# A change to a kernel

A Trainium2 kernel in raw Bass. Each change is traced through the code before it is run; then its result is given, and at the end why.

## The inputs

From the reference program:

~~~python
D_MODEL = 1024
BATCH = 1
SEQ = 512
DEPTH = 2
NORM_EPS = 1e-6
N_BUCKETS = 32
MAX_DISTANCE = 128
N_ATTN_HEADS = 8
SSM_HEADS = 8
SSM_HEAD_DIM = 64
SSM_D_INNER = SSM_HEADS * SSM_HEAD_DIM
SSM_GROUPS = 2
SSM_STATE = 128
SSM_CONV = 4
SSM_CHUNK = 128
SSM_CONV_CH = SSM_D_INNER + 2 * SSM_GROUPS * SSM_STATE
DSA_HEADS = N_ATTN_HEADS
DSA_HEAD_DIM = 64
IDX_HEADS = 4
IDX_DIM = 64
DSA_TOPK = 256
DSA_Q_BLOCK = 128
EVEN_SPLITS = (SSM_D_INNER, SSM_CONV_CH, SSM_HEADS, DSA_HEADS * DSA_HEAD_DIM, DSA_HEAD_DIM, DSA_HEAD_DIM, IDX_HEADS * IDX_DIM, IDX_DIM, IDX_HEADS)
EVEN_COLS = sum(EVEN_SPLITS)
EVEN_MIX = SSM_D_INNER + DSA_HEADS * DSA_HEAD_DIM
NSA_HEADS = N_ATTN_HEADS
NSA_KV_GROUPS = 2
NSA_HEAD_DIM = 128
NSA_KV_DIM = NSA_KV_GROUPS * NSA_HEAD_DIM
CMP_BLOCK = 32
CMP_STRIDE = 16
SEL_BLOCK = 64
SEL_TOPN = 16
WINDOW = 512
NSA_Q_BLOCK = 32
ODD_SPLITS = (NSA_HEADS * NSA_HEAD_DIM,) + (NSA_KV_DIM,) * 6 + (3 * NSA_HEADS,)
ODD_COLS = sum(ODD_SPLITS)
~~~

The reference program's inputs, by name, type and shape:

~~~text
x: float32 [1, 512, 1024]
rel_bias: float32 [32, 8]
attn_norm: float32 [2, 1024]
ffn_norm: float32 [2, 1024]
even_w_in: float32 [1, 1024, 2508]
even_conv_w: float32 [1, 4, 1024]
even_conv_b: float32 [1, 1024]
even_dt_bias: float32 [1, 8]
even_a_log: float32 [1, 8]
even_d_skip: float32 [1, 8]
even_ssm_norm: float32 [1, 512]
even_q_norm: float32 [1, 64]
even_k_norm: float32 [1, 64]
even_w_out: float32 [1, 1024, 1024]
odd_w_in: float32 [1, 1024, 2584]
odd_q_norm: float32 [1, 128]
odd_kc_norm: float32 [1, 128]
odd_ks_norm: float32 [1, 128]
odd_kw_norm: float32 [1, 128]
odd_cmp_pos_k: float32 [1, 32, 128]
odd_cmp_pos_v: float32 [1, 32, 128]
odd_cmp_k_w1: float32 [1, 4096, 128]
odd_cmp_k_w2: float32 [1, 128, 128]
odd_cmp_v_w1: float32 [1, 4096, 128]
odd_cmp_v_w2: float32 [1, 128, 128]
odd_w_out: float32 [1, 1024, 1024]
moe_router_group: float32 [2, 1024, 4]
moe_router_expert: float32 [2, 4, 1024, 8]
moe_w_gate: float32 [2, 32, 1024, 512]
moe_w_up: float32 [2, 32, 1024, 512]
moe_w_down: float32 [2, 32, 512, 1024]
~~~

## The kernel

This version passes the check below. Parts that the changes do not touch are left out, as marked.

~~~python
from contextlib import ExitStack, contextmanager
import numpy as np
import concourse.bass as bass
from concourse import mybir
F32 = mybir.dt.float32
BF16 = mybir.dt.bfloat16
I32 = mybir.dt.int32
ALU = mybir.AluOpType
ACT = mybir.ActivationFunctionType
AX = mybir.AxisListType
P = 128
SEQ, DM = 512, 1024
NT = SEQ // P
KD = DM // P
EPS = 1e-6
NEG = -1e30
CLAMP = 1e20
TAKEN = -3e38
NB, HEADS = 32, 8
BIAS_W = 2 * SEQ
TW = SEQ + P * (NT - 1)
# ... lines 22 to 38 left out
OG, OD = 2, 128
# ... lines 40 to 47 left out
MG, EPG = 4, 8
NE = MG * EPG
FF = 512
NA = 2 * SEQ
CAP = 64
NX = (NA - 1) // (CAP + 1)
NBLK = NE + NX
ROWS = NBLK * CAP
NR = MG + NE
FH = FF // 2
EW = 2 * KD * FF + (FF // P) * DM
RING = 3
# ... lines 60 to 62 left out
O_X = RING * EW
O_HT = O_X + NT * DM
# ... lines 65 to 76 left out
def wait_apart(eng, *waits):
    waits = [(sem, value if isinstance(value, int) else eng.to_reg(value)) for sem, value in waits]
    if not isinstance(waits[0][1], int):
        eng.wait_ge(waits[0][0], 1)
    for sem, value in waits:
        eng.wait_ge(sem, value)
class Chain:
    def __init__(self, eng, sem):
        self.eng, self.sem, self.n, self.term = eng, sem, 0, None
# ... lines 86 to 92 left out
    def loose(self, ins):
        self.n += 1
        ins.then_inc(self.sem, 1)
    def enter(self, i, per_trip):
        self.term, self.start, self.per = i * per_trip, self.n, per_trip
# ... lines 98 to 100 left out
COUNTS_ON = {
# ... lines 102 to 106 left out
    "hid_c": ("decay", 8), "kcT": ("z_silu", 4), "kc_ms": ("y_ms", 4), "kc_n": ("dA", 1), "kc_raw": ("a_exp", 1),
    "kc_rstd": ("y_rstd", 4), "kc_ss": ("acum", 1), "kc_turned": ("acum_mm", 1), "ok_n": ("mt", 8),
    "ok_out": ("tok_out", 8), "ok_turned": ("tok_turned", 8), "oq_n": ("qn", 4), "oq_out": ("qk_out", 6),
# ... lines 110 to 116 stand in the diff
class Env:
    def __init__(self, nc, ctx):
        self.nc, self.ctx, self.sems = nc, ctx, {}
    def sb(self, name, shape, dt=F32):
        return self.ctx.enter_context(self.nc.sbuf_tensor(name, shape, dt))
# ... lines 122 to 131 left out
def build(nc, ins, out):
    ctx = ExitStack()
    with ctx:
        ctx.enter_context(nc.allow_non_contiguous_dma(reason="small parameters, channels onto partitions"))
        env = Env(nc, ctx)
        sb, S = env.sb, env.s
        dram = lambda name, shape: nc.dram_tensor(name, shape, F32, kind="Internal").ap()
        arena = sb("arena", [P, ARENA])
        bank = [ctx.enter_context(nc.psum_tensor(f"bank{n}", [P, 512], F32)) for n in range(8)]
        def at(off, *dims):
# ... lines 142 to 148 stand in the diff
        tri = sb("tri", [P, P])
        onesb = sb("onesb", [P, P], BF16)
        tri_strict = sb("tri_strict", [P, P], BF16)
        score_base = sb("score_base", [P, SEQ])
        minus1 = sb("minus1", [P, 3])
        nhalf = sb("nhalf", [P, 36])
        iota32 = sb("iota32", [P, NE])
# ... lines 156 to 161 stand in the diff
        xt = at(O_X, NT, DM)
        hT = at(O_HT, KD, SEQ)
        rows = at(O_ROWS, NT, DM)
# ... lines 165 to 173 left out
        def norm_pool(pool, tag):
            for i in range(NT):
# ... lines 176 to 178 left out
                nc.gpsimd.tensor_scalar(s_, s_, 1.0 / DM, EPS, ALU.mult, ALU.add).then_inc(S("norm_ms"), 1)
# ... lines 180 to 189 left out
        def turn_pe(pe, tag, src, ready, then=None):
# ... lines 191 to 205 left out
        def turn_evac(eng, tag, dst, i, half):
# ... lines 207 to 209 left out
            ins_ = nc.vector.tensor_copy(d, b) if half else nc.scalar.activation(d, b, ACT.Copy)
            ins_.then_inc(S(f"turn_out{half}"), 1)
# ... lines 212 to 218 left out
        class Attention:
# ... lines 220 to 239 left out
            def pe(self, pe):
                if self.first:
                    pe.sem_inc(self.sem("tr"), 4)
                    pe.sem_inc(self.sem("pv"), 2)
# ... lines 244 to 280 left out
            def act(self, act):
                if self.first:
                    act.sem_inc(self.sem("pt"), 2)
                with self.loop(act) as (it, v):
                    for t in range(self.U + 2):
                        if t >= 2:
# ... lines 287 to 292 left out
                            nc.scalar.activation(self.pT[0:w, t % 2, 0:nk, :], split(bank[2 + t % 2][0:w, 0:nk * P], nk, P),
                                                 ACT.Copy).then_inc(self.sem("pt"), 1)
# ... lines 295 to 306 left out
            def dve(self, dve, link):
                if self.first:
                    dve.sem_inc(self.sem("lg"), 4)
                    dve.sem_inc(self.sem("o"), O_FIRST)
                with self.loop(dve, link) as (it, v):
                    for t in range(self.U + 5):
                        if t < self.U:
# ... lines 314 to 317 left out
                            first = i == 0 and b == 0
                            wait_apart(dve, (self.sem("qk"), n + 1), (self.sem("tr"), n + 1),
                                       *([(self.sem("biases"), self.staged(it, s))] if first else []))
                            ins_ = nc.vector.tensor_tensor_reduce(
                                out=self.p[:, t % 4, 0:L], in0=score_bank[t % 4][:, 0:L], in1=br["bias"](self.biases[s]),
                                scale=-1.0, scalar=3e38, op0=ALU.add, op1=ALU.min, accum_out=negm)
                            if br.get("clamp"):
                                link(ins_)
                                ins_ = nc.vector.tensor_scalar(negm, negm, CLAMP, None, ALU.min)
                            ins_.then_inc(self.sem("lg"), 1)
# ... lines 328 to 334 left out
            def stage(self, act, it, s):
                wait_apart(act, (self.sem("o"), self.m0 + (it - 1) * M + (s + 1) * NT + O_FIRST))
                nc.scalar.activation(self.queries[s], self.q_of(it, s), ACT.Copy).then_inc(self.sem("queries"), 1)
# ... lines 338 to 388 left out
        selm = split(arena[:, e0:e0 + NT * SEQ // 2].bitcast(BF16), NT, SEQ); e0 += NT * SEQ // 2
# ... lines 390 to 469 left out
        def load_bias(sp, done):
            src = bass.AP(bias_row_d.tensor, 0, [[1, P], [BIAS_W, HEADS], [1, TW]])
            sp.dma_start(T, src).then_inc(S(done), 16)
        def even_pe(pe):
# ... lines 474 to 603 left out
            pe.wait_ge(S("selm"), NT - 1)
# ... lines 605 to 610 left out
        def even_act(act):
# ... lines 612 to 614 left out
            for half in range(2):
                act.wait_ge(S("bias_mm"), half + 1)
                nc.scalar.activation(brow[0:HEADS, half * 512:(half + 1) * 512], bank[4 + half][0:HEADS, :],
                                     ACT.Copy).then_inc(S("brow"), 1)
# ... lines 619 to 625 left out
            nc.scalar.activation(ikB[HD:P, :], bank[J_IK][HD:P, :], ACT.Copy).then_inc(S("ep_ev"), 1)
            ev(J_IW, iw[:], split(bank[J_IW][:, 0:NT * IH], NT, IH)).then_inc(S("ep_ev"), 1)
            turned(act, "n0")
            for u, (i, h) in enumerate(SC):
                L = (i + 1) * P
                act.wait_ge(S("ix_mm"), u + 1)
                if u >= 2:
                    act.wait_ge(S("ix_acc"), u - 1)
                nc.scalar.activation(relu[:, u % 2, 0:L], bank[4 + u % 2][:, 0:L], ACT.Relu,
                                     scale=float(ID * IH) ** -0.5).then_inc(S("ix_relu"), 1)
# ... lines 636 to 668 left out
            for i in range(NT):
                act.wait_ge(S("tok_turned"), 2 * i + 1)
                nc.scalar.activation(xtok[:, i, :], bank[4][:, :], ACT.Copy).then_inc(S("tok_out"), 1)
                act.wait_ge(S("tok_turned"), 2 * i + 2)
                nc.scalar.activation(btok[:, i, :], bank[5][:, 0:SG * SN], ACT.Copy).then_inc(S("tok_out"), 1)
# ... lines 674 to 677 left out
            for i in range(NT):
# ... lines 679 to 685 left out
                nc.scalar.activation(qrows[:, i, :], bank[4 + i % 2][:, :], ACT.Copy).then_inc(S("ep_ev"), 1)
# ... lines 687 to 694 left out
            nc.scalar.activation(kA[0:HD, :], bank[0][0:HD, :], ACT.Copy, scale=head_gain[0:HD, 1:2]).then_inc(S("qk_out"), 1)
            nc.scalar.activation(kB[HD:P, :], bank[0][HD:P, :], ACT.Copy, scale=head_gain[HD:P, 1:2]).then_inc(S("qk_out"), 1)
# ... lines 697 to 702 left out
            act.wait_ge(S("selm"), NT - 1)
            act.wait_ge(S("ix_mm"), len(SC))
# ... lines 705 to 708 left out
        def even_pool(pool):
            steps = 0
            def c(ins_):
                nonlocal steps
                steps += 1
                ins_.then_inc(S("pool_const"), 1)
            g_ = nc.gpsimd
            c(g_.memset(ident[:], 0.0)); c(g_.memset(ones[:], 1.0)); c(g_.memset(onesb[:], 1.0)); c(g_.memset(tri[:], 1.0))
            c(g_.memset(tri_strict[:], 1.0)); c(g_.memset(score_base[:], 0.0)); c(g_.memset(nhalf[:], -0.5))
            c(g_.memset(minus1[:], -1.0))
            c(g_.iota(iota32[:], [[1, NE]], base=0, channel_multiplier=0, allow_small_or_imprecise_dtypes=True))
# ... lines 720 to 725 stand in the diff
            c(g_.affine_select(out=tri[:], in_=tri[:], compare_op=ALU.is_ge, fill=0.0, base=0,
                               pattern=[[1, P]], channel_multiplier=-1))
            c(g_.affine_select(out=tri_strict[:], in_=tri_strict[:], compare_op=ALU.is_gt, fill=0.0, base=0,
                               pattern=[[1, P]], channel_multiplier=-1))
# ... lines 730 to 735 stand in the diff
            g_.memset(ikA, 0.0).then_inc(S("pads"), 1)
            g_.memset(ikB, 0.0).then_inc(S("pads"), 1)
            g_.memset(xbcT[:, :, 0:TAPS - 1], 0.0).then_inc(S("pads"), 1)
            g_.memset(kA, 0.0).then_inc(S("pads"), 1)
            g_.memset(kB, 0.0).then_inc(S("pads"), 1)
            norm_pool(pool, "n0")
            pool.wait_ge(S("par_in"), 16 * 12)
            g_.tensor_scalar(head_gain[:, 0:1], head_gain[:, 0:1], HD ** -0.5, None, ALU.mult).then_inc(S("hgain"), 1)
            sums = 0
            for c in range(CT):
                pool.wait_ge(S("taps"), TAPS * (c + 1))
                for k in range(1, TAPS):
                    ins_ = g_.tensor_tensor(xbcS[:, c, :], xbcS[:, c, :], tap[c % 2][:, k - 1, :], ALU.add)
                    if k < TAPS - 1:
                        sums += 1
                        ins_.then_inc(S("tap_sum"), 1)
                        pool.wait_ge(S("tap_sum"), sums)
                ins_.then_inc(S("conv"), 1)
            def head_norm(n, sums):
                pool.wait_ge(S("ssq"), n + 1)
                g_.tensor_scalar(sums, sums, 1.0 / HD, EPS, ALU.mult, ALU.add).then_inc(S("ssq_ms"), 1)
                pool.wait_ge(S("ssq_ms"), n + 1)
                half = split(nhalf[:, 0:sums.shape[1] * sums.shape[2]], sums.shape[1], sums.shape[2])
                g_.tensor_tensor(sums, sums, half, ALU.pow).then_inc(S("ssq_rstd"), 1)
            for i in range(NT):
                pool.wait_ge(S("y_sq"), 2 * i + 2)
                g_.tensor_scalar(ssg[:], ssg[:], 1.0 / (DI // SG), EPS, ALU.mult, ALU.add).then_inc(S("y_ms"), 1)
                pool.wait_ge(S("y_ms"), i + 1)
                g_.tensor_tensor(ssg[:], ssg[:], nhalf[:, 0:2], ALU.pow).then_inc(S("y_rstd"), 1)
# ... lines 765 to 769 left out
        def even_dve(dve, link):
# ... lines 771 to 775 left out
            for u, (i, h) in enumerate(SC):
# ... lines 777 to 779 left out
                v_.scalar_tensor_tensor(sc, relu[:, u % 2, 0:L], iw[:, i, h:h + 1],
                                        score_base[:, SEQ - L:] if h == 0 else sc, ALU.mult, ALU.add).then_inc(S("ix_acc"), 1)
                dve.wait_ge(S("ix_acc"), u + 1)
# ... lines 783 to 795 left out
            for i in range(1, NT):
# ... lines 797 to 802 left out
                v_.tensor_scalar(selm[:, i, 0:L], sc, TAKEN / 2, NEG, ALU.is_gt, ALU.mult).then_inc(S("selm"), 1)
            def key_sums():
                dve.wait_ge(S("sq"), 1)
                v_.tensor_reduce(ssq[:, :, HEADS:HEADS + 1], kjunk, AX.X, ALU.add).then_inc(S("ssq"), 1)
            def query_sums(i):
                dve.wait_ge(S("sq"), i + 2)
                v_.tensor_reduce(ssq[:, i, 0:HEADS], split(junk[:, i, :], HEADS, HD), AX.X, ALU.add).then_inc(S("ssq"), 1)
# ... lines 810 to 819 left out
            for i in range(NT):
# ... lines 821 to 826 left out
                for g in range(SG):
                    for h in range(4):
                        hh = 4 * g + h
                        ins_ = v_.tensor_scalar(seg[:, g, h, :], bank[6 + g][:, h * P:(h + 1) * P],
                                                acum[:, i, hh:hh + 1], 0.0, ALU.subtract, ALU.min)
                    ins_.then_inc(S("seg"), 1)
# ... lines 833 to 842 left out
                for g in range(SG):
                    dve.wait_ge(S("decay"), 2 * i + g + 1)
                    dve.wait_ge(S("cbm"), i + 1)
                    v_.tensor_tensor(seg[:, g], seg[:, g], cbm[:, g:g + 1, :].broadcast_to((P, 4, P)), ALU.mult).then_inc(S("mt"), 1)
# ... lines 847 to 853 left out
                if i < NT - 1:
# ... lines 855 to 857 left out
                    else:
                        link(v_.tensor_tensor(split(state, SH, SD), split(state, SH, SD), heads_bc(cdecay[:], SD), ALU.mult))
                        v_.tensor_tensor(state, state, bank[2][:, :], ALU.add).then_inc(S("state"), 1)
# ... lines 861 to 870 left out
                for g in range(SG):
                    cs = slice(g * 256, (g + 1) * 256)
                    ins_ = v_.scalar_tensor_tensor(rows_m[:, 0, i, cs], y_t[:, cs], ssg[:, g:g + 1], ssm_gain[:, cs],
                                                   ALU.mult, ALU.mult)
                ins_.then_inc(S("ssm_row"), 1)
            query_sums(NT - 1)
            dve.wait_ge(S("ssq_rstd"), 1)
            for q in range(2):
                v_.tensor_tensor(krn[:, :, q * HD:(q + 1) * HD], kvd[:, :, 0:HD],
                                 ssq[:, :, HEADS:HEADS + 1].broadcast_to((P, NT, HD)), ALU.mult).then_inc(S("kn"), 1)
# ... lines 881 to 890 left out
        def loop_pairs(eng, link=None):
# ... lines 892 to 897 left out
        def flat(ap):
            return ap.rearrange("p a b -> p (a b)")
# ... lines 900 to 1046 left out
        def odd_act(act):
# ... lines 1048 to 1050 left out
            def ev(n, dst, src):
                act.wait_ge(S("op_mm"), past("op_mm") + n + 1)
                nc.scalar.activation(dst, src, ACT.Copy).then_inc(S("op_ev"), 1)
# ... lines 1054 to 1077 left out
            nc.scalar.activation(kc_rows, split(bank[4][0:NC, 0:OG * OD], OG, OD), ACT.Copy).then_inc(S("kc_raw"), 1)
            act.wait_ge(S("c_rows"), past("c_rows") + 2)
            nc.scalar.activation(vc, split(bank[5][0:NC, 0:OG * OD], OG, OD), ACT.Copy).then_inc(S("kc_raw"), 1)
            ev_queries(1)
            act.wait_ge(S("kc_turned"), past("kc_turned") + 1)
            nc.scalar.activation(kcT, split(bank[7][:, 0:OG * NC], OG, NC), ACT.Copy, scale=qk_gain[:, 3:4]).then_inc(S("kcT"), 1)
            act.wait_ge(S("qscale"), past("qscale") + 1)
            for half in range(2):
                for i in range(NT):
                    n = NT * half + i
                    act.wait_ge(S("oq_turned"), past("oq_turned") + n + 1)
                    nc.scalar.activation(oqT[:, 4 * half:4 * half + 4, i * P:(i + 1) * P], split(bank[2 + n % 2][:, :], 4, P),
                                         ACT.Copy, scale=qk_gain[:, 0:1]).then_inc(S("oq_out"), 1)
# ... lines 1091 to 1097 left out
        def odd_pool(pool):
            g_ = nc.gpsimd
            norm_pool(pool, "n2")
            pool.wait_ge(S("opar_in"), past("opar_in") + 16 * 8)
            g_.tensor_scalar(qk_gain[:, 0:1], qk_gain[:, 0:1], OD ** -0.5, None, ALU.mult).then_inc(S("qscale"), 1)
            def head_rstd(n, done, cols):
                pool.wait_ge(S("oss"), past("oss") + done)
                o = oss[:, :, cols]
                g_.tensor_scalar(o, o, 1.0 / OD, EPS, ALU.mult, ALU.add).then_inc(S("oss_ms"), 1)
                pool.wait_ge(S("oss_ms"), past("oss_ms") + n)
                g_.tensor_tensor(o, o, split(nhalf[:, 0:4 * NT], NT, 4), ALU.pow).then_inc(S("oss_rstd"), 1)
# ... lines 1109 to 1111 left out
            g_.tensor_scalar(kc_ss[:], kc_ss[:], 1.0 / OD, EPS, ALU.mult, ALU.add).then_inc(S("kc_ms"), 1)
            pool.wait_ge(S("kc_ms"), past("kc_ms") + 1)
            g_.tensor_tensor(kc_ss[:], kc_ss[:], nhalf[0:NC, 0:OG], ALU.pow).then_inc(S("kc_rstd"), 1)
# ... lines 1115 to 1117 left out
        def odd_dve(dve, link):
            v_ = nc.vector
            norm_turns(dve, "n2")
            for i in range(NT):
                dve.wait_ge(S("op_ev"), past("op_ev") + K_K + i + 1)
                for q in range(2):
                    k_ = krows[:, q, i, :]
                    link(v_.tensor_tensor(ojunk, k_, k_, ALU.mult))
                    ins_ = v_.tensor_reduce(oss[:, i, HEADS + 2 * q:HEADS + 2 * q + 2], split(ojunk, OG, OD), AX.X, ALU.add)
                    if q == 0:
                        link(ins_)
                    else:
                        ins_.then_inc(S("oss"), 1)
                        dve.wait_ge(S("oss"), past("oss") + i + 1)
            dve.wait_ge(S("opar_in"), past("opar_in") + 16 * 8)
            for q in range(2):
                for g in range(OG):
                    src = cT[:, q, g, :]
                    win = bass.AP(src.tensor, src.offset, [list(src.ap[0]), [1, CB], [CS, NC]])
                    v_.tensor_tensor(blk[q][:, :, g * NC:(g + 1) * NC], win,
                                     posT[:, q, :].unsqueeze(2).broadcast_to((P, CB, NC)), ALU.add).then_inc(S("blk"), 1)
# ... lines 1139 to 1143 left out
            def query_squares(half):
                for i in range(NT):
# ... lines 1146 to 1148 left out
                    v_.tensor_reduce(oss[:, i, 4 * half:4 * half + 4], split(qjunk, 4, OD), AX.X, ALU.add).then_inc(S("oss"), 1)
# ... lines 1150 to 1162 left out
            v_.tensor_reduce(kc_ss[:].unsqueeze(2), kc_sq, AX.X, ALU.add).then_inc(S("kc_ss"), 1)
            dve.wait_ge(S("kc_rstd"), past("kc_rstd") + 1)
            v_.tensor_tensor(kc_rows, kc_rows, kc_ss[:].unsqueeze(2).broadcast_to((NC, OG, OD)), ALU.mult).then_inc(S("kc_n"), 1)
# ... lines 1166 to 1173 left out
        def loop_heads(eng, link=None):
# ... lines 1175 to 1207 left out
        def o_branch(i, q):
            return dict(L=(i + 1) * P, D=OD, bias=lambda b: b[:, tile_bias(i)],
                        k=lambda v: flat(kT[:, q, bass.ds(v[0], 1), 0:(i + 1) * P]),
                        v=lambda v, kt: flat(split(vv[:, q, kt, :], OG, OD)[:, bass.ds(v[0], 1), :]))
        odd_att = Attention("oa", [[o_compressed(i), o_branch(i, 0), o_branch(i, 1)] for i in range(NT)],
                            loop_heads, HEADS // STAGES,
                            [at(O_CT + n * SEQ, SEQ) for n in range(STAGES)],
                            [at(O_KROWS + n * TW, TW) for n in range(STAGES)],
                            lambda it, s: flat(oqT[:, bass.ds(2 * it + s, 1), :]),
# ... lines 1217 to 1223 stand in the diff
        blk_rows = sb("blk_rows", [P, CAP])
        def half_of(ap):
            return ap.bitcast(BF16)
        HB = DM // 2
        spare = [at(O_HT + n * HB, HB) for n in range(8)]
        parts = [[half_of(gain[:, 0:HB]), half_of(gain[:, HB:DM]), half_of(score_base[:]), half_of(spare[4])],
# ... lines 1230 to 1232 left out
        pick = split(half_of(at(m0, NT * CAP // 2)), NT, CAP); m0 += NT * CAP // 2
        xe = at(m0, 512); m0 += 512
        xeT = at(m0, 4, P); m0 += 512
        hidT = at(m0, 2, P); m0 += 256
        act_g = at(m0, FH); m0 += FH
# ... lines 1238 to 1244 stand in the diff
        lgt = at(r0, NT, NR); r0 += NT * NR
        cand = at(r0, NT, EPG); r0 += NT * EPG
        eqs = at(r0, NT, EPG); r0 += NT * EPG
        oh_g = at(r0, NT, MG); r0 += NT * MG
        es = at(r0, NT, EPG); r0 += NT * EPG
        oh_e = at(r0, 2, NT, EPG); r0 += 2 * NT * EPG
        prod = at(r0, 2 * NT, NE); r0 += 2 * NT * NE
        oh = at(r0, 2, NT, NE); r0 += 2 * NT * NE
        oh_sum = split(arena[:, r0:r0 + NT * NE // 2].bitcast(BF16), NT, NE); r0 += NT * NE // 2
        before = at(r0, NT, NE); r0 += NT * NE
# ... lines 1255 to 1258 left out
        cmp_ = at(r0, NE, MORE); r0 += NE * MORE
        cmpx = at(r0, NX, NE); r0 += NX * NE
        more_f = at(r0, 1 + NX); r0 += 1 + NX
        small = at(r0, 12, NT); r0 += 12 * NT
        pos = at(r0, 2 * NT); r0 += 2 * NT
        base = at(r0, 2 * NT); r0 += 2 * NT
# ... lines 1265 to 1270 stand in the diff
                src = ins[name][layer, bass.ds(e, 1)].rearrange("e (h p j) f -> p (e h) (j f)", h=2, j=4)
                sp.dma_start(wgu[u][:, n].rearrange("p (h j) f -> p h (j f)", h=2), src).then_inc(S(f"{t}_wgu{u}"), 16)
        def down_weights(sp, t, layer, e, u):
            src = ins["moe_w_down"][layer, bass.ds(e, 1)].rearrange("e (h p j) d -> p (e h) (j d)", h=2, j=2)
            sp.dma_start(wd[u].rearrange("p (h j) d -> p h (j d)", h=2), src).then_inc(S(f"{t}_wd{u}"), 16)
        def weights(sp, t, layer, e, u):
            gate_up_weights(sp, t, layer, e, u)
            down_weights(sp, t, layer, e, u)
        def pick_ones(link):
            for i in range(NT):
                first = nc.vector.tensor_scalar(pick[:, i, :], blk_rows[:], dest_f[:, i:i + 1], None, ALU.is_equal)
# ... lines 1282 to 1287 left out
        def pick_rows():
            for part in range(3):
                for i in range(NT):
                    for h in range(2):
                        mm = nc.tensor.matmul(bank[4][h * CAP:(h + 1) * CAP, :], pick[:, i, :],
                                              parts[part][i][:, h * 512:(h + 1) * 512],
                                              start=(part == 0 and i == 0), stop=(part == 2 and i == NT - 1))
            return mm
# ... lines 1296 to 1314 left out
        def down_mms(u):
            for n in range(FF // P):
                fh, j = n // 2, n % 2
                for dh in range(2):
# ... lines 1319 to 1328 stand in the diff
            if i < NT - 1:
                act.wait_ge(S(f"{t}_rest"), (NT - 1) * L + i + 1)
            else:
                act.wait_ge(S(f"{t}_rest_last"), L + 1)
            nc.scalar.activation(parts[1][i], rows[:, i, :], ACT.Copy).then_inc(S(f"{t}_mid"), 1)
        def rest(eng, op, t, L, i):
            eng.wait_ge(S(f"{t}_hi"), NT * L + i + 1)
            op(rows[:, i, :], rows[:, i, :], parts[0][i],
               ALU.subtract).then_inc(S(f"{t}_rest" if i < NT - 1 else f"{t}_rest_last"), 1)
# ... lines 1338 to 1345 stand in the diff
            wait_apart(dve, (S(f"{t}_picked"), c + 1))
            pick_ones(link).then_inc(S(f"{t}_ones"), 1)
        def picked(pe, t, c):
            pe.wait_ge(S(f"{t}_ones"), c + 1)
            pe.wait_ge(S(f"{t}_rows"), c + 1)
            pick_rows().then_inc(S(f"{t}_picked"), 1)
# ... lines 1352 to 1359 left out
        def gate_up(pe, t, c, cu, u):
            pe.wait_ge(S(f"{t}_xT"), c + 2)
            pe.wait_ge(S(f"{t}_hid"), c + 1)
            pe.wait_ge(S(f"{t}_wgu{u}"), 32 * (cu + 1))
# ... lines 1364 to 1367 left out
        def down(pe, t, c, cu, u):
            pe.wait_ge(S(f"{t}_hT"), c + 2)
            pe.wait_ge(S(f"{t}_y"), c + 1)
            pe.wait_ge(S(f"{t}_wd{u}"), 16 * (cu + 1))
# ... lines 1372 to 1374 left out
            copy_x().then_inc(S(f"{t}_xT"), 1)
        def silu(act, t, c):
# ... lines 1377 to 1388 stand in the diff
            nc.vector.tensor_tensor(hid, act_g, bank[1][:, FH:2 * FH], ALU.mult).then_inc(S(f"{t}_hid"), 1)
        def hid_out(dve, t, c):
            dve.wait_ge(S(f"{t}_hturn"), c + 2)
            nc.vector.tensor_copy(hidT, split(bank[2][:, 0:2 * P], 2, P)).then_inc(S(f"{t}_hT"), 1)
        def per_expert(eng, L, body, link=None):
            with eng.Fori(0, TRIPS) as it:
                if link:
                    link.enter(it, 2 * NT * RING)
                for u in range(RING):
                    body(it * RING + u, it * RING + u + L * NE, it + L * uses(u), u, 2)
                if link:
                    link.leave(TRIPS)
            for u in range(NE - RING * TRIPS):
                e = RING * TRIPS + u
                body(e, e + L * NE, TRIPS + L * uses(u), u, NE - 1 - e)
# ... lines 1404 to 1411 stand in the diff
            with eng.If(n > 0):
                fence(eng, t, layer)
                if first:
                    first()
                if body:
                    with eng.Fori(0, NX) as j:
                        with eng.If(n > j):
                            body(j)
                        with eng.Else():
                            eng.nop()
                        eng.nop()
                if last:
                    last(n)
            with eng.Else():
                if none:
                    none()
                else:
                    eng.nop()
            eng.nop()
        def moe_sp(sp, L, mixed, prev_norm, att):
            t, x = "m", f"mx{L}"
            rows_ready(sp, prev_norm, NT)
            sp.dma_start(gain[:], bcast_rows(ins["ffn_norm"][L, :], DM)).then_inc(S("gain_in"), 16)
# ... lines 1435 to 1443 left out
            sp.wait_ge(S(f"{t}_routed"), past("m_routed") + L + 1)
# ... lines 1445 to 1457 left out
            def body(j):
                sp.wait_ge(S(f"{x}_step"), j * X_STEPS + 1)
                e = sp.value_load(more_i[0:1, bass.ds(j + 1, 1)], min_val=0, max_val=NE - 1)
                weights(sp, x, L, e, 0)
            further(sp, t, L, body, last=lambda n: wait_apart(sp, (S(f"{x}_step"), n * X_STEPS + 1)))
            if L == 0:
                sp.wait_ge(S(f"{t}_picked"), NE + 1)
                sp.dma_start(gain[:], bcast_rows(ins["attn_norm"][1, :], DM)).then_inc(S("gain_in"), 16)
        def moe_pe(pe, L):
            t, x = "m", f"mx{L}"
            pe.sem_inc(S(f"{x}_step"), 1)
            if L == 0:
                pe.sem_inc(S(f"{t}_dn"), 1)
                pe.sem_inc(S(f"{t}_hturn"), 1)
                pe.sem_inc(S(f"{t}_xturn"), 1)
                pe.sem_inc(S(f"{t}_picked"), 1)
# ... lines 1474 to 1493 left out
            pe.wait_ge(S(f"{t}_mid"), NT * (L + 1))
            pe.wait_ge(S(f"{t}_lo"), NT * (L + 1))
# ... lines 1496 to 1501 stand in the diff
                    x_turn(pe, t, c + 1)
                if after >= 2:
                    picked(pe, t, c + 2)
                hid_turn(pe, t, c)
                down(pe, t, c, cu, u)
# ... lines 1507 to 1513 stand in the diff
                pe.wait_ge(S(f"{x}_wgu0"), 32 * (j + 1))
                gate_up_mms(0).then_inc(S(f"{x}_step"), 1)
                x_step(pe, x, j, X_HID)
                turn_hidden().then_inc(S(f"{x}_step"), 1)
                x_step(pe, x, j, X_HT)
                pe.wait_ge(S(f"{x}_wd0"), 16 * (j + 1))
                down_mms(0).then_inc(S(f"{x}_step"), 1)
            further(pe, t, L, more)
        def moe_act(act, L, x_ready):
            t, x = "m", f"mx{L}"
            if L == 0:
# ... lines 1525 to 1532 stand in the diff
                if i == 0:
                    rows_ready(act, f"m{L}n", NT)
# ... lines 1535 to 1547 left out
            def body(e, c, cu, u, after):
                silu(act, t, c)
                if after >= 1:
# ... lines 1551 to 1572 stand in the diff
            rest(pool, nc.gpsimd.tensor_tensor, t, L, NT - 1)
            for i in range(NT):
# ... lines 1575 to 1600 stand in the diff
            if L == 0:
                dve.sem_inc(S(f"{t}_hid"), 1)
                dve.sem_inc(S(f"{t}_hT"), 1)
# ... lines 1604 to 1628 left out
            for k in range(2):
                ins_ = v_.tensor_tensor(oh[:, k].rearrange("p i (g e) -> p i g e", g=MG), oh_g.unsqueeze(3).broadcast_to((P, NT, MG, EPG)),
                                        oh_e[:, k].unsqueeze(2).broadcast_to((P, NT, MG, EPG)), ALU.mult)
                link(ins_)
            v_.tensor_tensor(oh_sum, oh[:, 0], oh[:, 1], ALU.add).then_inc(S(f"{t}_oh"), 1)
# ... lines 1634 to 1640 left out
            dve.wait_ge(S(f"{t}_cnt"), past("m_cnt") + L + 1)
# ... lines 1642 to 1649 left out
            ohf = oh.rearrange("p k i e -> p (k i) e")
            for k in range(2):
                (link if k else link.loose)(v_.tensor_tensor(
                    split(prod.rearrange("p a b -> p (a b)"), 2, NT, NE)[:, k], oh[:, k], before, ALU.mult))
            link(v_.tensor_reduce(pos.unsqueeze(2), prod, AX.X, ALU.add))
            for tab, o in ((row_off[:], base), (xrow, xbase)):
                link(v_.tensor_tensor(prod, ohf, tab.unsqueeze(1).broadcast_to((P, 2 * NT, NE)), ALU.mult))
                link(v_.tensor_reduce(o.unsqueeze(2), prod, AX.X, ALU.add))
# ... lines 1658 to 1671 stand in the diff
            link(v_.tensor_scalar(more_i[:], more_f, float(NE - 1), None, ALU.min))
            dve.sem_inc(S(f"{t}_routed"), 1)
            def body(e, c, cu, u, after):
                if after >= 2:
                    ones_for(dve, t, c + 2, link)
                hidden(dve, t, c)
                hid_out(dve, t, c)
            per_expert(dve, L, body, link)
# ... lines 1680 to 1687 stand in the diff
                x_step(dve, x, j, X_HTURN)
# ... lines 1689 to 1697 stand in the diff
                    norm_row(dve, "n2", i - 1)
            if L == 0:
                norm_row(dve, "n2", NT - 1)
        block = ctx.enter_context(nc.Block())
        @block.sync
        def _(sp):
# ... lines 1704 to 1707 left out
            for i in range(NT):
                sp.wait_ge(S("m_x"), 2 * NT + 2 * i + 2)
                sp.dma_start(out[0, i * P:(i + 1) * P, :], xt[:, i, :]).then_inc(S("out"), 16)
# ... lines 1711 to 1755 left out
~~~

## The check

Each version is built for the chip and then run in the instruction-level simulator with its race detector on. The run must end, and the outputs must be finite and agree with the reference within bounds. A version can fail by a data race, a semaphore race, a deadlock, NaN or inf, wrong values, a read of memory that it has not written, or a refusal by the build. The simulator fills memory that was never written with NaN and refuses most reads of bytes that still belong to an earlier tile.

## Change 1, to the kernel above

~~~diff
--- before.py
+++ after.py
@@ -110,7 +110,7 @@
     "oq_turned": ("qk_turned", 5), "oss": ("ssq", 5), "oss_ms": ("ssq_ms", 5), "oss_rstd": ("ssq_rstd", 5),
     "qscale": ("hgain", 1),
     "m_rw": ("bias_out", 16), "m_rmm": ("bias_mm", 2), "m_oh": ("conv", 8),
-    "m_cnt": ("ix_mm", 12), "m_dest": ("ix_acc", 12), "m_routed": ("selm", 3),
+    "m_cnt": ("ix_mm", 12), "m_routed": ("selm", 3),
 }
 def past(name):
     return COUNTS_ON[name][1] if name in COUNTS_ON else 0
@@ -142,7 +142,7 @@
             n = int(np.prod(dims))
             return split(arena[:, off:off + n], *dims) if len(dims) > 1 else arena[:, off:off + n]
         bias_row_d = dram("bias_row_d", [HEADS, BIAS_W])
-        y_d = [dram(f"y_d{n}", [ROWS, DM]) for n in range(2)]
+        y_d = [dram(f"y_d{n}", [2 * NA, 512]) for n in range(2)]
         ident = sb("ident", [P, P])
         identb = sb("identb", [P, P], BF16)
         ones = sb("ones", [P, P])
@@ -156,6 +156,9 @@
         row_off = sb("row_off", [P, NE])
         more_at = sb("more_at", [P, MORE])
         first_rows = sb("first_rows", [P, CAP])
+        y_row = sb("y_row", [P, 2, NT])
+        half_row = sb("half_row", [P, 1])
+        slot_row = sb("slot_row", [P, NE + 1], I32)
         gain = sb("gain", [P, DM])
         ss = sb("ss", [P, NT])
         rstd = sb("rstd", [P, NT])
@@ -720,6 +723,8 @@
             c(g_.iota(row_off[:], [[CAP, NE]], base=0, channel_multiplier=0, allow_small_or_imprecise_dtypes=True))
             c(g_.iota(more_at[:], [[CAP, MORE]], base=CAP, channel_multiplier=0, allow_small_or_imprecise_dtypes=True))
             c(g_.iota(first_rows[:], [[1, CAP]], base=0, channel_multiplier=0, allow_small_or_imprecise_dtypes=True))
+            c(g_.iota(y_row[:], [[2, 2], [4 * P, NT]], base=1, channel_multiplier=4, allow_small_or_imprecise_dtypes=True))
+            c(g_.iota(half_row[:], [[1, 1]], base=0, channel_multiplier=1, allow_small_or_imprecise_dtypes=True))
             pool.wait_ge(S("pool_const"), steps)
             c(g_.affine_select(out=ident[:], in_=ident[:], compare_op=ALU.not_equal, fill=1.0, base=0,
                                pattern=[[-1, P]], channel_multiplier=1))
@@ -730,6 +735,7 @@
             c(g_.affine_select(out=score_base[:, SEQ - P:], in_=score_base[:, SEQ - P:], compare_op=ALU.is_ge, fill=NEG,
                                base=0, pattern=[[-1, P]], channel_multiplier=1))
             c(g_.memset(relb[:], 1.0))
+            c(g_.tensor_scalar(half_row[:], half_row[:], float(CAP), -1.0, ALU.is_ge, ALU.add))
             pool.wait_ge(S("pool_const"), steps)
             g_.tensor_copy(identb[:], ident[:]).then_inc(S("consts"), 1)
             g_.sem_inc(S("relb_ones"), 1)
@@ -1217,7 +1223,6 @@
                             lambda it, s: flat(T[:, bass.ds(2 * it + s, 1), :]),
                             o_work, odd_weigh, odd_finish, before=even_att)
         router_w = [sb(f"router_w{n}", [P, KD, NR]) for n in range(2)]
-        dest = sb("dest", [P, 2, NT], I32)
         weight = sb("weight", [P, 2, NT])
         more_i = sb("more_i", [P, 1 + NX], I32)
         dest_f = sb("dest_f", [P, 2 * NT])
@@ -1238,7 +1243,7 @@
         hid = at(m0, FH); m0 += FH
         yb = at(m0, RING, 512); m0 += RING * 512
         assert m0 <= O_ROWS + NT * DM
-        y_rows = at(O_HT, 2, NT, DM)
+        y_rows = at(O_HT, NT, 2, DM)
         wgu = [at(u * EW, 2, KD, FF) for u in range(RING)]
         wd = [at(u * EW + 2 * KD * FF, FF // P, DM) for u in range(RING)]
         r0 = 2 * EW + 2 * KD * FF
@@ -1265,6 +1270,12 @@
         xbase = at(r0, 2 * NT); r0 += 2 * NT
         over = at(r0, 2 * NT); r0 += 2 * NT
         onesr = at(r0, NE); r0 += NE
+        is_slot = at(r0, 2 * NT, 2, CAP); r0 += 2 * NT * P
+        named = at(r0, 2 * NT, NE); r0 += 2 * NT * NE
+        row_f = at(r0, NE); r0 += NE
+        no_row = at(r0, NE); r0 += NE
+        x_slot = at(EW, 2 * NT, 2, CAP)
+        x_row_f, x_no_row = at(EW + 1024, 1), at(EW + 1025, 1)
         assert r0 <= RING * EW
         def gate_up_weights(sp, t, layer, e, u):
             for n, name in enumerate(("moe_w_gate", "moe_w_up")):
@@ -1319,10 +1330,15 @@
                     mm = nc.tensor.matmul(bank[3][dh * CAP:(dh + 1) * CAP, :], hidT[:, j, fh * CAP:(fh + 1) * CAP],
                                           wd[u][:, n, dh * 512:(dh + 1) * 512], start=(n == 0), stop=(n == FF // P - 1))
             return mm
-        def store_y(act, t, layer, u, blk_n):
-            d = y_d[layer].rearrange("(b s) (h c) -> b h s c", s=CAP, h=2)[bass.ds(blk_n, 1)]
-            for h in range(2):
-                act.dma_start(d[:, h].rearrange("b s c -> (b s) c"), yb[h * CAP:(h + 1) * CAP, u, :]).then_inc(S(f"{t}_yout{u}"), 16)
+        def scatter_y(t, layer, u, n):
+            return nc.gpsimd.indirect_dma_start(
+                out=y_d[layer][:, :], out_offset=bass.IndirectOffsetOnAxis(ap=slot_row[:, n:n + 1], axis=0),
+                in_=yb[:, u, :], in_offset=None, bounds_check=2 * NA - 1, oob_is_err=False).then_inc(S(f"{t}_yout"), 16)
+        def rows_of_slots(dve, link, out_, src, f, missing, ready):
+            dve.wait_ge(*ready)
+            link.loose(nc.vector.tensor_scalar(missing, src, 0.5, 4.0 * NA, ALU.is_lt, ALU.mult))
+            link(nc.vector.tensor_scalar(f, src, half_row[:, 0:1], None, ALU.add))
+            return nc.vector.tensor_tensor(out_, f, missing, ALU.add)
         def high_part(act, t, L, i):
             nc.scalar.activation(parts[0][i], rows[:, i, :], ACT.Copy).then_inc(S(f"{t}_hi"), 1)
         def middle_part(act, t, L, i):
@@ -1338,8 +1354,8 @@
         def low_part(eng, op, t, L, i):
             eng.wait_ge(S(f"{t}_mid"), NT * L + i + 1)
             op(parts[2][i], rows[:, i, :], parts[1][i], ALU.subtract).then_inc(S(f"{t}_lo"), 1)
-        (X_ONES, X_PICKED, X_ROWS, X_TURN, X_XT, X_GU, X_G, X_HID, X_HTURN, X_HT, X_DN, X_Y) = range(1, 13)
-        X_STEPS = 12
+        (X_ONES, X_PICKED, X_SLOTS, X_ROWS, X_TURN, X_XT, X_GU, X_G, X_HID, X_HTURN, X_HT, X_DN, X_COPIED, X_Y) = range(1, 15)
+        X_STEPS = 14
         def x_step(eng, x, j, step):
             eng.wait_ge(S(f"{x}_step"), j * X_STEPS + 1 + step)
         def ones_for(dve, t, c, link):
@@ -1377,12 +1393,10 @@
             act.wait_ge(S(f"{t}_gu"), c + 1)
             act.wait_ge(S(f"{t}_hid"), c + 1)
             nc.scalar.activation(act_g, bank[1][:, 0:FH], ACT.Silu).then_inc(S(f"{t}_g"), 1)
-        def y_out(act, t, layer, c, cu, u, blk_n):
+        def y_out(act, t, c, u):
             act.wait_ge(S(f"{t}_dn"), c + 2)
-            act.wait_ge(S(f"{t}_yout{u}"), 16 * (cu + 1))
+            act.wait_ge(S(f"{t}_yfree"), c + 1)
             nc.scalar.activation(yb[:, u, :], bank[3][:, :], ACT.Copy).then_inc(S(f"{t}_y"), 1)
-            act.wait_ge(S(f"{t}_y"), c + 2)
-            store_y(act, t, layer, u, blk_n)
         def hidden(dve, t, c):
             dve.wait_ge(S(f"{t}_g"), c + 1)
             dve.wait_ge(S(f"{t}_hturn"), c + 1)
@@ -1404,8 +1418,7 @@
         def uses(u):
             return TRIPS + (1 if u < NE - RING * TRIPS else 0)
         def fence(eng, t, L):
-            for u in range(RING):
-                eng.wait_ge(S(f"{t}_yout{u}"), 32 * uses(u) * (L + 1) + 16)
+            eng.wait_ge(S(f"{t}_yfree"), NE * (L + 1) + RING)
         def further(eng, t, layer, body, first=None, last=None, none=None):
             eng.wait_ge(S("m_routed"), past("m_routed") + layer + 1)
             n = eng.value_load(more_i[0:1, 0:1], min_val=0, max_val=NX)
@@ -1496,6 +1509,11 @@
             picked(pe, t, L * NE)
             x_turn(pe, t, L * NE)
             picked(pe, t, L * NE + 1)
+            pe.wait_ge(S(f"{t}_named"), L + 1)
+            for n in range(2 * NT):
+                mm = nc.tensor.matmul(bank[5][:, 0:NE], flat(is_slot[:, n]), named[:, n, :],
+                                      start=(n == 0), stop=(n == 2 * NT - 1))
+            mm.then_inc(S(f"{t}_slots"), 1)
             def body(e, c, cu, u, after):
                 gate_up(pe, t, c, cu, u)
                 if after >= 1:
@@ -1507,7 +1525,11 @@
             per_expert(pe, L, body)
             def more(j):
                 x_step(pe, x, j, X_ONES)
-                pick_rows().then_inc(S(f"{x}_step"), 1)
+                pick_rows()
+                for n in range(2 * NT):
+                    mm = nc.tensor.matmul(bank[5][:, 0:1], flat(x_slot[:, n]), y_row[:, n // NT, n % NT:n % NT + 1],
+                                          start=(n == 0), stop=(n == 2 * NT - 1))
+                mm.then_inc(S(f"{x}_step"), 1)
                 x_step(pe, x, j, X_ROWS)
                 turn_rows().then_inc(S(f"{x}_step"), 1)
                 x_step(pe, x, j, X_XT)
@@ -1525,8 +1547,7 @@
                 act.sem_inc(S(f"{t}_xT"), 1)
                 act.sem_inc(S(f"{t}_y"), 1)
                 act.sem_inc(S(f"{t}_rows"), 1)
-                for u in range(RING):
-                    act.sem_inc(S(f"{t}_yout{u}"), 16)
+                act.sem_inc(S(f"{t}_yfree"), RING)
             norm_act(act, f"m{L}n", x_ready)
             for i in range(NT):
                 turn_evac(act, f"m{L}n", hT, i, 0)
@@ -1551,22 +1572,21 @@
                     x_out(act, t, c + 1)
                 if after >= 2:
                     rows_out(act, t, c + 2)
-                y_out(act, t, L, c, cu * 2, u, e)
+                y_out(act, t, c, u)
             per_expert(act, L, body)
             def more(j):
-                x_step(act, x, j, X_PICKED)
+                x_step(act, x, j, X_SLOTS)
                 copy_picked().then_inc(S(f"{x}_step"), 1)
                 x_step(act, x, j, X_TURN)
                 copy_x().then_inc(S(f"{x}_step"), 1)
                 x_step(act, x, j, X_GU)
                 nc.scalar.activation(act_g, bank[1][:, 0:FH], ACT.Silu).then_inc(S(f"{x}_step"), 1)
                 x_step(act, x, j, X_DN)
-                nc.scalar.activation(yb[:, 0, :], bank[3][:, :], ACT.Copy).then_inc(S(f"{x}_y"), 1)
-                act.wait_ge(S(f"{x}_y"), j + 1)
-                store_y(act, x, L, 0, NE + j)
-                act.wait_ge(S(f"{x}_yout0"), 32 * (j + 1))
-                act.sem_inc(S(f"{x}_step"), 1)
-            further(act, t, L, more, first=lambda: act.wait_ge(S(f"{x}_zero"), 16))
+                nc.scalar.activation(yb[:, 0, :], bank[3][:, :], ACT.Copy).then_inc(S(f"{x}_step"), 1)
+            further(act, t, L, more, last=lambda n: wait_apart(act, (S(f"{x}_step"), n * X_STEPS + 1)),
+                    none=lambda: fence(act, t, L))
+            for i in range(NT):
+                act.dma_start(flat(y_rows[:, i]), y_d[L].rearrange("(t a) c -> t (a c)", a=4)[i * P:(i + 1) * P, :]).then_inc(S(f"{t}_yin{i}"), 16)
         def moe_pool(pool, L):
             t, x = "m", f"mx{L}"
             norm_pool(pool, f"m{L}n")
@@ -1575,26 +1595,18 @@
                 if i == NT - 1:
                     pool.wait_ge(S(f"{t}_lo"), NT * L + 1)
                 low_part(pool, nc.gpsimd.tensor_tensor, t, L, i)
-            pool.wait_ge(S(f"{t}_dest"), past("m_dest") + L + 1)
-            def zero_rows():
-                nc.gpsimd.memset(at(EW, DM), 0.0).then_inc(S(f"{x}_zeroed"), 1)
-                pool.wait_ge(S(f"{x}_zeroed"), 1)
-                pool.dma_start(y_d[L][NE * CAP:, :].rearrange("(a p) c -> p a c", p=4 * NX),
-                               at(EW, 1, DM)[0:4 * NX].broadcast_to((4 * NX, CAP // 4, DM))).then_inc(S(f"{x}_zero"), 16)
-                pool.wait_ge(S(f"{x}_zero"), 16)
-            def fetch(n_rows):
-                for i in range(NT):
-                    for k in range(2):
-                        nc.gpsimd.indirect_dma_start(
-                            out=y_rows[:, k, i, :], out_offset=None, in_=y_d[L][0:n_rows, :],
-                            in_offset=bass.IndirectOffsetOnAxis(ap=dest[:, k, i:i + 1], axis=0)).then_inc(S(f"{t}_yin{i}"), 16)
-            def all_made(n):
-                wait_apart(pool, (S(f"{x}_step"), n * X_STEPS + 1))
-                fetch(ROWS)
-            def none():
-                fence(pool, t, L)
-                fetch(NE * CAP)
-            further(pool, t, L, None, zero_rows, all_made, none)
+            pool.wait_ge(S(f"{t}_slot_rows"), L + 1)
+            for e in range(NE):
+                pool.wait_ge(S(f"{t}_y"), L * NE + e + 2)
+                scatter_y(t, L, e % RING, e)
+                pool.wait_ge(S(f"{t}_yout"), 16 * (L * NE + e + 1))
+                pool.sem_inc(S(f"{t}_yfree"), 1)
+            def more(j):
+                x_step(pool, x, j, X_COPIED)
+                scatter_y(x, L, 0, NE)
+                pool.wait_ge(S(f"{x}_yout"), 16 * (j + 1))
+                pool.sem_inc(S(f"{x}_step"), 1)
+            further(pool, t, L, more)
         def moe_dve(dve, L, link):
             t, x = "m", f"mx{L}"
             v_ = nc.vector
@@ -1658,14 +1670,21 @@
             link(v_.tensor_scalar(over, pos, float(CAP), None, ALU.is_ge))
             link(v_.tensor_tensor(xbase, xbase, base, ALU.subtract))
             link(v_.tensor_tensor(xbase, xbase, over, ALU.mult))
-            link(v_.tensor_tensor(pos, pos, base, ALU.add))
-            link(v_.tensor_tensor(dest_f[:], pos, xbase, ALU.add))
-            link(v_.tensor_copy(blk_rows[:], first_rows[:]))
-            v_.tensor_copy(dest[:].rearrange("p k i -> p (k i)"), dest_f[:]).then_inc(S(f"{t}_dest"), 1)
-            dve.wait_ge(S(f"{t}_dest"), past("m_dest") + L + 1)
+            link(v_.tensor_tensor(base, pos, base, ALU.add))
+            link.loose(v_.tensor_copy(blk_rows[:], first_rows[:]))
+            link(v_.tensor_tensor(dest_f[:], base, xbase, ALU.add))
             dve.wait_ge(S(f"{t}_lo"), NT * L + 1)
             for c in range(2):
                 ones_for(dve, t, L * NE + c, link)
+            link.loose(v_.tensor_tensor(named, ohf, flat(y_row[:]).unsqueeze(2).broadcast_to((P, 2 * NT, NE)), ALU.mult))
+            for r in range(2):
+                ins_ = v_.tensor_tensor(is_slot[:, :, r, :], pos.unsqueeze(2).broadcast_to((P, 2 * NT, CAP)),
+                                        first_rows[:].unsqueeze(1).broadcast_to((P, 2 * NT, CAP)), ALU.is_equal)
+                if r:
+                    ins_.then_inc(S(f"{t}_named"), 1)
+            rows_of_slots(dve, link, slot_row[:, 0:NE], bank[5][:, 0:NE], row_f, no_row,
+                          (S(f"{t}_slots"), L + 1)).then_inc(S(f"{t}_slot_rows"), 1)
+            dve.wait_ge(S(f"{t}_slot_rows"), L + 1)
             link(v_.tensor_tensor(cmpx, xend.unsqueeze(1).broadcast_to((P, NX, NE)), iota32[:, 0:NX].unsqueeze(2).broadcast_to((P, NX, NE)), ALU.is_le))
             link(v_.tensor_reduce(more_f[:, 1:].unsqueeze(2), cmpx, AX.X, ALU.add))
             link(v_.tensor_copy(more_f[:, 0:1], xend[:, NE - 1:NE]))
@@ -1680,8 +1699,14 @@
             more_link = Chain(dve, S(f"{x}_chain"))
             def more(j):
                 dve.wait_ge(S(f"{x}_step"), j * X_STEPS + 1)
-                more_link.enter(j, 2 * NT)
+                more_link.enter(j, 2 * NT + 4)
+                for r in range(2):
+                    more_link.loose(v_.tensor_tensor(x_slot[:, :, r, :], dest_f[:].unsqueeze(2).broadcast_to((P, 2 * NT, CAP)),
+                                                     blk_rows[:].unsqueeze(1).broadcast_to((P, 2 * NT, CAP)), ALU.is_equal))
                 pick_ones(more_link).then_inc(S(f"{x}_step"), 1)
+                x_step(dve, x, j, X_PICKED)
+                rows_of_slots(dve, more_link, slot_row[:, NE:NE + 1], bank[5][:, 0:1], x_row_f, x_no_row,
+                              (S(f"{x}_step"), 1)).then_inc(S(f"{x}_step"), 1)
                 more_link.leave(NX)
                 x_step(dve, x, j, X_G)
                 nc.vector.tensor_tensor(hid, act_g, bank[1][:, FH:2 * FH], ALU.mult).then_inc(S(f"{x}_step"), 1)
@@ -1689,9 +1714,9 @@
                 nc.vector.tensor_copy(hidT, split(bank[2][:, 0:2 * P], 2, P)).then_inc(S(f"{x}_step"), 1)
             further(dve, t, L, more)
             for i in range(NT):
-                dve.wait_ge(S(f"{t}_yin{i}"), 32 * (L + 1))
+                dve.wait_ge(S(f"{t}_yin{i}"), 16 * (L + 1))
                 for k in range(2):
-                    v_.scalar_tensor_tensor(xt[:, i, :], y_rows[:, k, i, :], weight[:, k, i:i + 1], xt[:, i, :],
+                    v_.scalar_tensor_tensor(xt[:, i, :], y_rows[:, i, k, :], weight[:, k, i:i + 1], xt[:, i, :],
                                             ALU.mult, ALU.add).then_inc(S(f"{t}_x"), 1)
                     dve.wait_ge(S(f"{t}_x"), 2 * NT * L + 2 * i + k + 1)
                 if L == 0 and i >= 1:
~~~

### Trace

1. The hunks, in order.
   - `COUNTS_ON` loses `m_dest`.
   - `y_d` becomes [2048, 512]; `y_row`, `half_row` and `slot_row` are new SBUF tensors, with pool iotas and one `tensor_scalar` on `half_row`.
   - `dest` goes; `y_rows` changes from (2, NT, DM) to (NT, 2, DM) at `O_HT`.
   - Scratch `is_slot`, `named`, `row_f`, `no_row` is added after `onesr`; `x_slot`, `x_row_f`, `x_no_row` sit at `EW`.
   - `store_y` becomes `scatter_y` plus `rows_of_slots`; `X_STEPS` goes from 12 to 14.
   - `y_out` and `fence` use `yfree`. PE gains two matmul groups in bank 5.
   - ACT now fetches `y_rows` with four DMAs. Pool scatters; its zeroing and gathers go.
   - DVE builds `named`, `is_slot` and `slot_row`, and the combine loop waits for 16 instead of 32.

2. Are the row numbers right? `y_row` = 1 + 2k + 512i + 4p, which is 4t + 2k + 1 for token t = 128i + p. `half_row` is -1 for p < 64 and 0 above. A slot in the lower half therefore gives 4t + 2k, and in the upper half 4t + 2k + 1. The last is 4·511 + 2 + 1 = 2047, equal to `bounds_check=2 * NA - 1`. An empty slot gives 4095 or 4096, out of bounds and skipped under `oob_is_err=False`. Bank 3 holds output half `dh` on partitions 64·dh onward, which matches. Within one scatter the valid indices differ, as the Trainium skill's DMA page requires of indirect scatters. The numbers hold.

3. Constants: the `half_row` iota precedes the first `pool.wait_ge(S("pool_const"), steps)`, and its in-place `tensor_scalar` follows that wait. The next wait covers it before `identb`. Both operands are SBUF, legal for Pool.

4. Scratch: `r0` starts at wd[2], 4096 words long. Known parts before the additions are about 1600 words plus `cmp_` and hidden lines 1255 to 1258; the additions are 1024 + 256 + 32 + 32 = 1344. The exact total cannot be formed. Can SP load wd[2] over `is_slot` while PE reads it? DVE waits `S(slots) >= L + 1` inside `rows_of_slots`, then waits `slot_rows`, and only then increments `routed`. SP's printed wait on `routed` therefore follows the matmuls.

5. Deadlock at the start of the experts? DVE runs `ones_for` for c = 0 (`picked` >= 1, preset) and c = 1 (`picked` >= 2, from PE's first `picked`). PE does `picked` 0, `x_turn`, `picked` 1, then waits `named`; DVE issues `named` next. PE posts `slots`, DVE goes on. No cycle is visible.

6. The ring: `yfree` starts at 3. ACT for c = 0 waits for 1; for c = 3 it waits for 4, which Pool posts after scatter 0 completes; for c = 31 it waits for 32. Pool waits `y >= e + 2`, with `y` preset to 1, so e = 0 waits for 2. Slot `e % RING` agrees with u: e = 30 gives 0 and 31 gives 1. `fence` waits 35 in layer 0 and 67 in layer 1. Each scatter is followed by a wait for its full 16, so no two scatters share an incomplete count. Pool's first increment follows ACT's preset through `y`, so the increments are ordered.

7. Extra blocks: `more_link.enter(j, 2 * NT + 4)` must count two `x_slot` writes, one `missing` and one `f`: four. `x_slot` reads `blk_rows` before `pick_ones` advances it, and the chain's later links wait for counts that include the loose ones. The steps run ONES 1, PICKED 2, SLOTS 3, ROWS 4, through COPIED 13 and Y 14; each has one increment. `x_slot` lies in wgu[1], and `fence` places it after the last main expert. This closes.

8. The fetch: ACT waits on `fence` or on all extra steps, then issues `y_rows[:, i]` for i = 0..3 with no wait between them. Each increments its own `yin{i}` by 16, and DVE waits `16 * (L + 1)`. The DRAM view has 2048 elements per token, in order k then half. Counts and order agree.

9. Does the new `y_rows` layout meet another writer? `y_rows` is 8 · 1024 = 8192 words from `O_HT`. `hT = at(O_HT, KD, SEQ)` takes 4096 of them. The combine loop has an unchanged tail: `if L == 0 and i >= 1: norm_row(dve, "n2", i - 1)`, interleaved with the loop. The lines that set `O_ROWS` and the body of `norm_row` are left out. Printed lines bear on both: `assert m0 <= O_ROWS + NT * DM` bounds expert scratch by the end of `rows`, and `rows_ready(act, f"m{L}n", NT)` has `rows` filled by the norm. With `rows` following `hT`, `O_ROWS` = `O_HT` + 4096.

10. By hand under that placement. In the old layout, row i of k = 1 is at `O_HT` + 4096 + 1024i, exactly `rows[:, i]`. `norm_row(i - 1)` then overwrites only a block that the preceding trip consumed. In the new layout, block i is at `O_HT` + 2048i: block 2 covers 4096 to 6143, which is `rows[:, 0]` and `rows[:, 1]`; block 3 covers `rows[:, 2]` and `rows[:, 3]`. At i = 1 DVE has waited only for `yin0` and `yin1`, and `norm_row(0)` writes `rows[:, 0]`. ACT's DMA for block 2 writes the same bytes, and DVE waits `yin2` only on the next trip.

11. Does anything order these? The four DMAs have separate semaphores. `yin1` is raised by block 1's DMA, issued before block 2's, so `yin1` says nothing of block 2. No printed wait on `yin2` precedes `norm_row(0)`. Even with the DMA landed early, the norm would overwrite block 2, k = 0, before the i = 2 read, spoiling the values too.

12. Weighing: the scatter, the ring, the chain counts and the row arithmetic close. The exposed place is the layout of `y_rows` against the interleaved norm in layer 0, which occurs on every run if `rows` follows `hT`. The unordered write by DMA and DVE is met before the wrong values reach an output. The remaining doubt is the unseen `O_ROWS` and `norm_row`. The forecast is a data race.

Verdict before the run: it fails with a data race (chance of passing: 27 in 100).

### Result

The version failed with a data race.

~~~text
RaceCondition: Single-core race (core 0)
WRITE(arena) without proper synchronization with prior op WRITE(arena) that updates m_yin2 to 16, but this WRITE only waited on m_yin2 >= 0. The prior op is SDMA packets on HWDGE queue of Activation (qActDynamicHW) engines 0,1,2,3,4,5,6,7,8,9,10,11,12,13,14,15 (#2 on engine 0).
Prior Instruction I-4042 : ACT DMACopy out=[dt.float32@arena_set+45056:[[49152, 128], [1, 2048]]] in=[dt.float32@y_d0_set+524288:[[2048, 128], [1, 2048]]] queue=qActDynamicHW mode=Copy oob_is_err=True cce_op=AluOpType.bypass single_packet=False ant_dge_precooked=True  update:S[m_yin2]+=16
Current Instruction I-4045 : ACT Activation wait:S[m_x]>=2 out=[dt.float32@arena_set+45056:[[49152, 128], [1, 1024]], dt.float32@ss_set:[[4, 128], [1, 1]]] in=[dt.float32@arena_set+36864:[[49152, 128], [1, 1024]], 0, 1, 0] func=ActivationFunctionType.Square  update:S[norm_sq]++1
~~~

## Trying a fix

Steps 10 and 11 found the overlap: `arena_set+45056` is block 2 under `m_yin2` and `rows[:, 0]`. The second writer is ACT's Square, at `m_x` >= 2, rather than DVE. The old `y_rows` order must return, since early landing would still lose block 2.

~~~diff
--- before.py
+++ after.py
@@ -1244,5 +1244,5 @@
         yb = at(m0, RING, 512); m0 += RING * 512
         assert m0 <= O_ROWS + NT * DM
-        y_rows = at(O_HT, NT, 2, DM)
+        y_rows = at(O_HT, 2, NT, DM)
         wgu = [at(u * EW, 2, KD, FF) for u in range(RING)]
         wd = [at(u * EW + 2 * KD * FF, FF // P, DM) for u in range(RING)]
@@ -1587,5 +1587,5 @@
                     none=lambda: fence(act, t, L))
             for i in range(NT):
-                act.dma_start(flat(y_rows[:, i]), y_d[L].rearrange("(t a) c -> t (a c)", a=4)[i * P:(i + 1) * P, :]).then_inc(S(f"{t}_yin{i}"), 16)
+                act.dma_start(y_rows[:, :, i, :], y_d[L].rearrange("(t k h) c -> t k (h c)", k=2, h=2)[i * P:(i + 1) * P]).then_inc(S(f"{t}_yin{i}"), 16)
         def moe_pool(pool, L):
             t, x = "m", f"mx{L}"
@@ -1717,5 +1717,5 @@
                 dve.wait_ge(S(f"{t}_yin{i}"), 16 * (L + 1))
                 for k in range(2):
-                    v_.scalar_tensor_tensor(xt[:, i, :], y_rows[:, i, k, :], weight[:, k, i:i + 1], xt[:, i, :],
+                    v_.scalar_tensor_tensor(xt[:, i, :], y_rows[:, k, i, :], weight[:, k, i:i + 1], xt[:, i, :],
                                             ALU.mult, ALU.add).then_inc(S(f"{t}_x"), 1)
                     dve.wait_ge(S(f"{t}_x"), 2 * NT * L + 2 * i + k + 1)
~~~

Each DMA now writes two runs of 1024 words, 4096 apart; only the k = 1 run lies in `rows[:, i]`. DVE waits for `yin{i}` and reads both runs before `m_x` reaches 2i + 2, so ACT's Square on that row comes later. Space and semaphore counts stay the same. The three-dimensional DMA keeps matching shapes. Layer 1 ran behind the first failure and may hide another fault, but its printed counts agree, so a pass is likely. Chance of passing: 87 in 100.

The patched version passed the check.

The pass confirms the restored order in both layers; nothing was run on a chip. The patch cures the fault: it keeps the scatter, the four ACT fetches and the interleaved norm, giving up only the single 2048-word run per partition. "The old `y_rows` order must return" is too strong: holding the whole layer-0 norm, with the `norm_row` calls moved out of the combine loop, until `m_x` reaches 2 * NT would also protect the unread blocks. That `rows` begins at 45056 rests on the left-out `O_ROWS`. That the Squares of rows 1 to 3 wait for `m_x` at 2i + 2 rests on left-out lines too; the message prints only the wait of row 0.

## Why change 1 failed

The deciding rule is that a wait covers only what is ordered before the increments that it counts. `m_x >= 2` rests on `yin0`, through DVE's reads of block 0, and says nothing of `yin2`. Before the change the bytes at 45056 held the k = 1 half of block 0, so that same wait covered both their arrival and their last read.

A chip could compute wrong values. The Trainium skill's DMA page says that only the full semaphore count shows that data has landed, so either writer may land last. If the DMA lands first, the Square can destroy the i = 2, k = 0 rows before DVE reads them. The rule comes from the message and that page.

The trace in hindsight. Steps 9 to 11 decided it, by computing that block 2 covers `O_HT` + 4096 to 6143 and that `yin1` says nothing of it. A false identification is step 12's "unordered write by DMA and DVE", carried from step 10's "`norm_row(0)` writes `rows[:, 0]`" as the colliding access. The reported writer is ACT's Square, which needs only DVE's trip 0, not trip 1. The message neither reports nor refutes a write by `norm_row(0)` itself.

Steps 9 and 10 rested on the left-out `O_ROWS` and norm bodies. The message settles that a norm write lands at `O_HT` + 4096. The early-landing corruption in step 11 was not shown by a run.

To carry over. When a change reorders the dimensions of a buffer that overlays another, recompute which block lies under each row that interleaved work on any engine rewrites, and check that this work's wait covers that block's own DMA and its reader.
